# A change to a kernel

A Trainium2 kernel in Tile. Each change is traced through the code before it is run; then its result is given, and at the end why.

## The inputs

From the reference program:

~~~python
D_MODEL = 2048
BATCH = 1
SEQ = 512
DEPTH = 1
CHUNK = 64
LEFT_CHUNKS = 8
BAND = LEFT_CHUNKS + 1
N_HEADS = 16
HEAD_DIM = 64
ATTN_WIDTH = N_HEADS * HEAD_DIM
MAX_REL = 128
POOL_WINDOWS = (2, 4, 8, 16)
N_POOL_GROUPS = len(POOL_WINDOWS)
POOL_WIDTH = D_MODEL // 2
POOL_GROUP = POOL_WIDTH // N_POOL_GROUPS
IN_WIDTH = 3 * ATTN_WIDTH + POOL_WIDTH + 2 * D_MODEL
D_FF = ((8 * D_MODEL + 3 * 256 - 1) // (3 * 256)) * 256
EPS = 1e-6
NEG_INF = -1e30
kernel_name = "hybrid_chunk_attn_pool_gated_block"
_drawn_inputs = setup_inputs
def setup_inputs(seed: int = 0) -> dict:
    key = jax.random.key(seed)
    ks = jax.random.split(key, 16)
    f32 = jnp.float32
    def nrm(k, shape, fan_in):
        return jax.random.normal(k, shape, f32) * (fan_in ** -0.5)
    def gain(k, shape):
        return 1.0 + 0.02 * jax.random.normal(k, shape, f32)
    return {
        "x": jax.random.normal(ks[0], (BATCH, SEQ, D_MODEL), f32),
        "norm_mix": gain(ks[1], (DEPTH, D_MODEL)),
        "w_in": nrm(ks[2], (DEPTH, D_MODEL, IN_WIDTH), D_MODEL),
        "rel_bias": 0.1 * jax.random.normal(ks[3], (DEPTH, N_HEADS, 2 * MAX_REL + 1), f32),
        "pool_w": nrm(ks[4], (DEPTH, N_POOL_GROUPS, POOL_GROUP, POOL_GROUP), POOL_GROUP),
        "pool_scale": gain(ks[5], (DEPTH, POOL_WIDTH)),
        "w_branch_a": nrm(ks[6], (DEPTH, ATTN_WIDTH, D_MODEL), ATTN_WIDTH),
        "w_branch_b": nrm(ks[7], (DEPTH, POOL_WIDTH, D_MODEL), POOL_WIDTH),
        "w_out": nrm(ks[8], (DEPTH, D_MODEL, D_MODEL), D_MODEL),
        "norm_ffn": gain(ks[9], (DEPTH, D_MODEL)),
        "w_gate_up": nrm(ks[10], (DEPTH, D_MODEL, 2 * D_FF), D_MODEL),
        "w_down": nrm(ks[11], (DEPTH, D_FF, D_MODEL), D_FF),
        "norm_final": gain(ks[12], (D_MODEL,)),
    }
def setup_inputs(seed=0):
    import zlib
    import numpy as np
    out = dict(_drawn_inputs(seed))
    spreads = {}
    factors = {'norm_mix': 5.199,
     'rel_bias': 8.0,
     'pool_scale': 5.705,
     'norm_ffn': 14.193,
     'norm_final': 8.448}
    for name, (base, spread) in spreads.items():
        noise = np.random.default_rng([zlib.crc32(name.encode()), seed]).standard_normal(out[name].shape)
        drawn = base * np.exp(spread * noise) if base else spread * noise
        out[name] = __import__('jax').numpy.asarray(drawn.astype(out[name].dtype))
    for name, factor in factors.items():
        out[name] = (out[name] * factor).astype(out[name].dtype)
    return out
~~~

## The kernel

This version passes the check below. Parts that the changes do not touch are left out, as marked.

~~~python
import math
from collections import deque
from contextlib import ExitStack
import concourse.bass as bass
import concourse.tile as tile
from concourse import mybir
from concourse._compat import with_exitstack
from concourse.masks import make_identity
F32 = mybir.dt.float32
F32R = mybir.dt.float32r
AF = mybir.ActivationFunctionType
ALU = mybir.AluOpType
AX = mybir.AxisListType
P = 128
EPS = 1e-6
# ... lines 16 to 32 stand in the diff
    tc: tile.TileContext,
    x: bass.AP,
    norm_mix: bass.AP,
    w_in: bass.AP,
    rel_bias: bass.AP,
    pool_w: bass.AP,
    pool_scale: bass.AP,
    w_branch_a: bass.AP,
    w_branch_b: bass.AP,
    w_out: bass.AP,
    norm_ffn: bass.AP,
    w_gate_up: bass.AP,
    w_down: bass.AP,
    norm_final: bass.AP,
    out: bass.AP,
):
    nc = tc.nc
    _, S, D = x.shape
    NT = S // P
    KD = D // P
    H = rel_bias.shape[1]
    AW = w_branch_a.shape[1]
    DH = AW // H
    KA = AW // P
    PWID = w_branch_b.shape[1]
# ... lines 58 to 72 stand in the diff
        serial[0] += 1
        if pool is not None:
            return pool.tile([P, 512], dt, tag="b", name=f"{name}_{serial[0]}")
        return slots.tile([P, 512], dt, tag="t", name=f"{name}_{serial[0]}")
    def bank(kind):
        serial[0] += 1
        return psum.tile([P, 512], F32, tag=kind, name=f"ps{kind}_{serial[0]}", bufs=3 if kind == "d" else 5)
    mm = nc.tensor.matmul
    units = []
    def rows(w, r0, nk, c0, ncol):
        return w[r0:r0 + nk * P, c0:c0 + ncol].rearrange("(k p) c -> p k c", p=P)
    def add_panel(w, nk, c0, r0=0, cuts=None):
        k = 0
        for n in cuts or [KU] * (nk // KU):
            units.append((rows(w, r0 + k * P, n, c0, CU), n))
            k += n
# ... lines 89 to 117 stand in the diff
        i = state["use"]
        state["use"] += 1
        ready = i + (SPLIT if i >= len(FIRST_CUTS) else 2)
        hi_to(ready)
        if i < len(FIRST_CUTS):
            lo_to(ready)
# ... lines 124 to 130 stand in the diff
    def step():
        now, later[:] = list(later), []
        for fn in now:
            fn()
        since[0] += 1
        if waiting and since[0] >= spacing[0]:
            active.append(waiting.popleft())
            since[0] = 0
        for g in list(active):
            if next(g, "end") == "end":
                active.remove(g)
        for n in behind:
            lo_to(n)
            load_to(n + AHEAD)
        behind.clear()
    def drain():
        while active or waiting or later:
            step()
    def product(ps, wh, wl, ah, al, start, stop):
        mm(ps, wl, ah, start=start, stop=False)
        mm(ps, wh, ah, start=False, stop=False)
        mm(ps, wh, al, start=False, stop=stop)
    def panel(nk, ah, al, evac, before=None, kind="d"):
        banks = [bank(kind), bank(kind)]
        k0, half = 0, 0
        while k0 < nk:
            hi, lo, n = next_unit()
            for oc in range(2):
                if before is not None:
                    before(half)
                half += 1
                for k in range(n):
                    kk = k0 + k
                    c = slice(oc * P, (oc + 1) * P)
                    product(banks[oc], hi[:, k, c], lo[:, k, c], ah[kk], al[kk], kk == 0, kk == nk - 1)
                step()
                if k0 + n == nk:
                    evac(oc, banks[oc])
            k0 += n
    def split(src, name, scale=None, pool=None):
        h = slot(F32R, name + "h", pool)
        l = slot(F32R, name + "l", pool)
        if scale is None:
            nc.scalar.activation(h, src, AF.Copy)
            later.append(lambda: nc.vector.tensor_tensor(l, src, h.bitcast(F32), op=ALU.subtract))
        else:
            nc.scalar.activation(h, src, AF.Copy, scale=scale)
            later.append(lambda: nc.vector.scalar_tensor_tensor(
                l, src, scale, h.bitcast(F32), op0=ALU.mult, op1=ALU.subtract))
        return h, l
    def newton(y, a, t):
        nc.vector.tensor_tensor(t, y, y, op=ALU.mult)
        nc.vector.tensor_tensor(t, t, a, op=ALU.mult)
        nc.vector.tensor_scalar(y, y, -0.5, None, op0=ALU.mult)
        nc.vector.scalar_tensor_tensor(y, t, -3.0, y, op0=ALU.add, op1=ALU.mult)
    NB = AW // CU
    for i in range(NB):
        for part in range(3):
            add_panel(w_in, KD, part * AW + i * CU, cuts=FIRST_CUTS if i == part == 0 else None)
    for i in range(PWID // CU):
        add_panel(w_in, KD, 3 * AW + i * CU)
    GA, GB = 3 * AW + PWID, 3 * AW + PWID + D
    n_blk = D // CU
    b_order = [("g", 0), ("g", 1)] + [x for i in range(n_blk) for x in ((("y", i), ("g", i + 2)))]
    b_order = [x for x in b_order if x[1] < n_blk]
    for what, i in b_order:
        if what == "g":
            add_panel(w_in, KD, GB + i * CU)
        else:
            add_panel(w_branch_b, KB, i * CU)
# ... lines 201 to 239 stand in the diff
        if c != 1:
            load_to(min(AHEAD, c or 1))
    ident = const.tile([P, P], F32, name="ident")
    make_identity(nc, ident)
    warm = slot(mybir.dt.bfloat16, "warm")
# ... lines 245 to 252 stand in the diff
    nc.gpsimd.dma_start(rb_sb[:, 0:2 * MAX_REL + 1], rel_bias[0])
    nc.gpsimd.dma_start(grow2[0:KD], norm_ffn.rearrange("o (k p) -> (o k) p", p=P))
    nc.gpsimd.dma_start(grow2[KD:], pool_scale.rearrange("o (k p) -> (o k) p", p=P))
    w_ps = bank("d")
    for _ in range(WARM):
        mm(w_ps, warm[:, :P], warm, start=True, stop=True)
    gains = const.tile([P, 2 * KD + KB], F32, name="gains")
# ... lines 260 to 266 stand in the diff
        j = k * P - x_cols[c][0]
# ... lines 268 to 288 stand in the diff
            nc.vector.tensor_tensor_reduce(out=junk[:, :x_cols[c][1]], in0=xn[c][:, t], in1=xn[c][:, t], scale=1.0,
                                           scalar=0.0, op0=ALU.mult, op1=ALU.add, accum_out=ssq[:, t, c:c + 1])
            if t % 2:
                yield
    def row_rstd(ss, y, a, tmp):
        nc.vector.tensor_reduce(a, ss, axis=AX.X, op=ALU.add)
        nc.vector.tensor_scalar(a, a, 1.0 / D, EPS, op0=ALU.mult, op1=ALU.add)
        nc.scalar.activation(y, a, AF.Sqrt)
        nc.vector.reciprocal(y, y)
        newton(y, a, tmp)
    def first_norm(then):
        yield
        yield
        for c in range(len(x_cols)):
            yield from squares(c)
        row_rstd(ssq, rstd, small[:, 0], small[:, 1])
        yield
        ps = bank("a")
# ... lines 307 to 309 left out
        ps = bank("a")
# ... lines 311 to 315 left out
    last = 2 * MAX_REL
# ... lines 317 to 321 left out
    def evac_q(pair, ps):
        tmp = slot(F32, "qf")
# ... lines 324 to 327 left out
        def rest():
            nc.vector.tensor_tensor(qa[HIHALF], tmp[LOHALF], qa.bitcast(F32)[LOHALF], op=ALU.subtract)
            nc.vector.tensor_tensor(qb[LOHALF], tmp[HIHALF], qb.bitcast(F32)[HIHALF], op=ALU.subtract)
        later.append(rest)
        Q[2 * pair], Q[2 * pair + 1] = qa, qb
    def evac_k(pair, ps):
        tmp = slot(F32, "kf")
        nc.vector.tensor_tensor(tmp, ps, r_bc, op=ALU.mult)
        ka, kb, kl = slot(F32R, "ka"), slot(F32R, "kb"), slot(F32R, "kl")
# ... lines 337 to 340 left out
        def rest():
            nc.vector.tensor_tensor(kl[LOHALF], tmp[LOHALF], ka.bitcast(F32)[LOHALF], op=ALU.subtract)
            nc.vector.tensor_tensor(kl[HIHALF], tmp[HIHALF], kb.bitcast(F32)[HIHALF], op=ALU.subtract)
# ... lines 344 to 346 left out
    def panel_v(i, pool):
        banks = [bank("d"), bank("d")]
        k0 = 0
        while k0 < KD:
            hi, lo, n = next_unit()
            for b in range(2):
                for k in range(n):
                    kk = k0 + k
                    for t in (2 * b, 2 * b + 1):
                        o = banks[b][:, (t % 2) * CU:(t % 2 + 1) * CU]
                        tok = slice(t * P, (t + 1) * P)
                        first = kk == 0 and t % 2 == 0
                        final = kk == KD - 1
# ... lines 360 to 379 left out
    def attention(h):
        i, pair, odd = h // (CU // DH), h // 2, h % 2
        hh = h % (CU // DH)
# ... lines 383 to 385 left out
        nc.sync.dma_start(bias, bass.AP(tensor=rb_dram.tensor, offset=rb_dram.offset + h * BW + 1,
                                        ap=[[1, P], [1, 512]]))
# ... lines 388 to 390 left out
        ps = {}
        def scores(t):
# ... lines 393 to 397 left out
            tok = slice(t * P, (t + 1) * P)
# ... lines 399 to 467 left out
        done = 0
# ... lines 469 to 483 left out
    def turn_ahead(half):
        for k in X_TURNS.get(half, ()):
            turn_x(k)
    q0 = []
    def q0_evac():
        for m in range(2):
            evac_q(m, q0[m])
            yield
    midpool = ctx.enter_context(ExitStack())
    mid = None
    turn_x(0)
    lo_to(1)
    turn_x(1)
    norm_gen = first_norm(q0_evac)
    active.append(norm_gen)
# ... lines 499 to 505 stand in the diff
            xpool.close()
            mid = midpool.enter_context(tc.tile_pool(name="mid", bufs=N_SLOTS_B, reuse_waits="tile"))
        else:
            panel(KD, XH, XL, lambda oc, ps, i=i: evac_q(2 * i + oc, ps))
            panel(KD, XH, XL, lambda oc, ps, i=i: evac_k(2 * i + oc, ps))
        panel_v(i, mid)
        for h in range(CU // DH):
            waiting.append(attention(i * (CU // DH) + h))
    U = {}
# ... lines 515 to 521 stand in the diff
    YBH, YBL = {}, {}
    def pooling(g):
        w = WINDOWS[g]
        pw = slot(F32, "pw")
        nc.sync.dma_start(pw.rearrange("p (k e) -> p k e", k=2), pool_w[g].rearrange("(k p) e -> p k e", p=P))
        pwh, pwl = split(pw, "pw")
        yield
        dh, dl = [], []
        for j in range(2):
            u = U.pop(2 * g + j)
            prev, sh = u, 1
            while sh < w:
                s = slot(F32, "s")
                nc.vector.tensor_tensor(s[:, sh:], prev[:, sh:], prev[:, :512 - sh], op=ALU.add)
# ... lines 536 to 541 left out
            nc.vector.tensor_tensor(d[:, :w], d[:, :w], u[:, :w], op=ALU.subtract)
            a, b = split(d, "d")
            dh.append(a)
            dl.append(b)
            yield
        yield
        for e in range(2):
            ps = bank("a")
            for k in range(2):
                c = slice(k * 256 + e * P, k * 256 + (e + 1) * P)
                product(ps, pwh[:, c], pwl[:, c], dh[k], dl[k], k == 0, k == 1)
            m = 2 * g + e
            yield
            YBH[m], YBL[m] = split(ps, "yb", gains[:, 2 * KD + m:2 * KD + m + 1], mid)
            yield
# ... lines 557 to 563 stand in the diff
        nc.scalar.activation(SG[m], SG[m], AF.Sigmoid)
    def evac_b(m, ps):
        T[m] = SG.pop(m)
        nc.vector.tensor_tensor(T[m], ps, T[m], op=ALU.mult)
# ... lines 568 to 578 stand in the diff
            if i == 1:
                drain()
        else:
            panel(KB, YBH, YBL, lambda oc, ps, i=i: evac_b(2 * i + oc, ps))
    YAH, YAL = {}, {}
    def split_ya():
        for j in range(KA):
            YAH[j], YAL[j] = split(YA[j], "ya", pool=mid)
            if j % 2:
# ... lines 588 to 740 stand in the diff
def kernel(**inputs):
# ... lines 742 to 748 stand in the diff
        arrays[f"in_{name}"] = a
        args.append(nc.dram_tensor(f"in_{name}", a.shape, mybir.dt.from_np(a.dtype), kind="ExternalInput").ap())
    args.append(nc.dram_tensor("out_0", _OUT, F32, kind="ExternalOutput").ap())
    with tile.TileContext(nc) as tc:
        hybrid_block_kernel(tc, *args)
    r = run_bass_kernel_spmd(nc, [arrays], core_ids=[0])
    return r.results[0]["out_0"]
~~~

## The check

Each version is built for the chip and then run in the instruction-level simulator with its race detector on. The run must end, and the outputs must be finite and agree with the reference within bounds. A version can fail by a data race, a semaphore race, a deadlock, NaN or inf, wrong values, a read of memory that it has not written, or a refusal by the build. The simulator fills memory that was never written with NaN and refuses most reads of bytes that still belong to an earlier tile. Tile gives a tile its slot at its first write; tiles of one tag take their slots in the order in which the code first writes them, while other ready work may be reordered; a deadlock over slots is found when the kernel is built. The race detector takes semaphore waits and drains, with what follows from them, as order. Queue order serves between TensorE's matmuls and transposes, except in the row-tile case below; on another engine it does not order a compute instruction's write after an earlier compute instruction's read, whatever the distance. It also counts as data races, when nothing orders them, two engines on one PSUM bank and 32-partition quadrant, reads included; two matmuls from different row tiles of one tiling mode into one bank and quadrant; and two Pool instructions in which different Q7 cores both read or both write the same 16 partitions, the cores being counted from each operand's start partition. A wait on an engine's compute instruction covers its earlier compute instructions. Most reads of SBUF or PSUM bytes last written under another tensor's name are refused, padding included.

## Change 1, to the kernel above

~~~diff
--- before.py
+++ after.py
@@ -16,17 +16,21 @@
 NEG_INF = -1e30
 MAX_REL = 128
 WINDOWS = (2, 4, 8, 16)
-N_SLOTS = 64
+N_SLOTS = 31
 N_SLOTS_B = 16
 KU = 4
 CU = 256
 AHEAD = 3
 SPLIT = 3
 FIRST_CUTS = (2, 2, 4, 4, 4)
-FF_BLOCKS = (12, 12, 10, 10)
-KT_LAST = 4
-M_EARLY = 10
 WARM = 7
+PRODUCTS = ("P1", "P5", "P6", "P3", "P7", "P2", "P4")
+NP = len(PRODUCTS)
+NPAIR = 4
+N_RAW2 = 6
+N_C = 6
+LOAD_AHEAD = 7
+T_BY_DMA = False
 @with_exitstack
 def hybrid_block_kernel(
     ctx: ExitStack,
@@ -58,15 +62,20 @@
     KB = PWID // P
     F = w_down.shape[1]
     KF = F // P
-    assert S == 512 and DH == 64 and sum(FF_BLOCKS) == KF
+    assert S == 512 and DH == 64
     x = x[0]
     w_in, w_out, w_gate_up, w_down = w_in[0], w_out[0], w_gate_up[0], w_down[0]
     w_branch_a, w_branch_b, pool_w = w_branch_a[0], w_branch_b[0], pool_w[0]
     out = out[0]
     const = ctx.enter_context(tc.tile_pool(name="const", bufs=1))
     stage = ctx.enter_context(tc.tile_pool(name="stage", bufs=1))
-    slots = ctx.enter_context(tc.tile_pool(name="slots", bufs=N_SLOTS))
-    psum = ctx.enter_context(tc.tile_pool(name="psum", bufs=1, space=bass.MemoryType.PSUM))
+    early = ctx.enter_context(ExitStack())
+    const1 = early.enter_context(tc.tile_pool(name="const1", bufs=1))
+    slots = early.enter_context(tc.tile_pool(name="slots", bufs=N_SLOTS))
+    xtiles = ctx.enter_context(ExitStack())
+    xhl = xtiles.enter_context(tc.tile_pool(name="xhl", bufs=2 * KD, side="right"))
+    early_ps = ctx.enter_context(ExitStack())
+    psum = early_ps.enter_context(tc.tile_pool(name="psum", bufs=1, space=bass.MemoryType.PSUM))
     ctx.enter_context(tc.manual_schedule())
     serial = [0]
     def slot(dt=F32, name="t", pool=None):
@@ -89,29 +98,32 @@
         assert k == nk
     state = {"load": 0, "hi": 0, "lo": 0, "use": 0}
     raw_t, hi_t, lo_t, behind = {}, {}, {}, []
+    def staged(kind, i, dt=F32R):
+        return stage.tile([P, KU * CU], dt, tag=kind, name=f"{kind}{i}", bufs=AHEAD if kind == "raw" else SPLIT)
+    def ku(t, nk):
+        return t[:, :nk * CU].rearrange("p (k c) -> p k c", c=CU)
     def load_to(n):
         while state["load"] < min(n, len(units)):
             i = state["load"]
             ap, nk = units[i]
-            raw_t[i] = stage.tile([P, KU, CU], F32, tag="raw", name=f"raw{i}", bufs=AHEAD)
-            nc.sync.dma_start(raw_t[i][:, :nk], ap)
+            raw_t[i] = staged("raw", i, F32)
+            nc.sync.dma_start(ku(raw_t[i], nk), ap)
             state["load"] += 1
     def hi_to(n):
         while state["hi"] < min(n, len(units)):
             i = state["hi"]
-            nk = units[i][1]
+            m = units[i][1] * CU
             load_to(i + 1)
-            hi_t[i] = stage.tile([P, KU, CU], F32R, tag="hi", name=f"hi{i}", bufs=SPLIT)
-            nc.scalar.activation(hi_t[i][:, :nk], raw_t[i][:, :nk], AF.Copy)
+            hi_t[i] = staged("hi", i)
+            nc.scalar.activation(hi_t[i][:, :m], raw_t[i][:, :m], AF.Copy)
             state["hi"] += 1
     def lo_to(n):
         while state["lo"] < min(n, len(units)):
             i = state["lo"]
-            nk = units[i][1]
+            m = units[i][1] * CU
             hi_to(i + 1)
-            lo_t[i] = stage.tile([P, KU, CU], F32R, tag="lo", name=f"lo{i}", bufs=SPLIT)
-            nc.vector.tensor_tensor(lo_t[i][:, :nk], raw_t[i][:, :nk], hi_t[i][:, :nk].bitcast(F32),
-                                    op=ALU.subtract)
+            lo_t[i] = staged("lo", i)
+            nc.vector.tensor_tensor(lo_t[i][:, :m], raw_t[i][:, :m], hi_t[i].bitcast(F32)[:, :m], op=ALU.subtract)
             del raw_t[i]
             state["lo"] += 1
     def next_unit():
@@ -124,7 +136,8 @@
         else:
             behind.append(ready)
         load_to(ready + AHEAD - 1)
-        return hi_t.pop(i), lo_t.pop(i), units[i][1]
+        nk = units[i][1]
+        return ku(hi_t.pop(i), nk), ku(lo_t.pop(i), nk), nk
     active, waiting, later = [], deque(), []
     since = [99]
     spacing = [6]
@@ -201,39 +214,12 @@
     for i in range(n_blk):
         add_panel(w_in, KD, GA + i * CU)
         add_panel(w_branch_a, KA, i * CU)
-    for i in range(n_blk):
-        add_panel(w_out, KD, i * CU)
-    def cuts_of(n):
-        cuts = []
-        while n:
-            m = KU if n > 2 * KU or n == KU or n == 2 * KU else min(KU, (n + 1) // 2)
-            cuts.append(m)
-            n -= m
-        return cuts
-    ff_order = []
-    starts = [sum(FF_BLOCKS[:b]) for b in range(len(FF_BLOCKS))]
-    for b, n in enumerate(FF_BLOCKS):
-        for f in range(0, n, 2):
-            if b == 0 or f > 0:
-                ff_order.append(("gu", b, f))
-        if b + 1 < len(FF_BLOCKS):
-            ff_order.append(("gu", b + 1, 0))
-        ff_order.append(("down", b, 0))
-    for what, b, f in ff_order:
-        if what == "gu":
-            c = (starts[b] + f) * P
-            add_panel(w_gate_up, KD, c)
-            add_panel(w_gate_up, KD, F + c)
-        else:
-            for i in range(D // CU):
-                n = FF_BLOCKS[b] - (KT_LAST if b == len(FF_BLOCKS) - 1 else 0)
-                add_panel(w_down, n, i * CU, starts[b] * P, cuts_of(n))
     x_cols = [(0, 128), (128, 128), (256, 256), (512, 512), (1024, 512), (1536, 512)]
     xpool = ctx.enter_context(ExitStack())
     xn_pool = xpool.enter_context(tc.tile_pool(name="xn", bufs=1, reuse_waits="tile"))
     xn = [xn_pool.tile([P, NT, n], F32, name=f"xn{c}") for c, (f0, n) in enumerate(x_cols)]
-    grow = const.tile([KD, P], F32, name="grow")
-    grow2 = const.tile([KD + KB, P], F32, name="grow2")
+    grow = const1.tile([KD, P], F32, name="grow")
+    grow2 = const1.tile([KD + KB, P], F32, name="grow2")
     nc.sync.dma_start(grow, norm_mix.rearrange("o (k p) -> (o k) p", p=P))
     for c, (f0, n) in enumerate(x_cols):
         nc.sync.dma_start(xn[c], x[:, f0:f0 + n].rearrange("(t p) f -> p t f", p=P))
@@ -245,8 +231,6 @@
     nc.vector.memset(warm, 0.0)
     ones = slot(F32, "ones")[:, :P]
     nc.vector.memset(ones, 1.0)
-    onesr = const.tile([P, P], F32R, name="onesr")
-    nc.vector.tensor_copy(onesr, ones)
     nc.scalar.activation(ones, ones, AF.Copy)
     BW = 640
     rb_sb = slot(F32, "rb")[:H]
@@ -260,7 +244,6 @@
     g_ps = bank("a")
     nc.tensor.transpose(g_ps[:, :KD], grow, ident[:KD, :KD])
     nc.vector.tensor_copy(gains[:, :KD], g_ps[:, :KD])
-    xt_dram = tc.dram_tile([KD, P, 512], F32, name="xt_dram")
     XH, XL = [None] * KD, [None] * KD
     def turn_x(k):
         c = max(c for c, (f0, n) in enumerate(x_cols) if f0 <= k * P)
@@ -268,21 +251,16 @@
         ps = bank("a")
         for t in range(NT):
             nc.tensor.transpose(ps[:, t * P:(t + 1) * P], xn[c][:, t, j:j + P], ident)
-        XH[k], XL[k], xt = slot(F32R, "xh"), slot(F32R, "xl"), slot(F32, "xt")
+        XH[k], XL[k] = (xhl.tile([P, 512], F32R, tag="x", name=f"x{n}{k}") for n in "hl")
+        xt = slot(F32, "xt")
         g = gains[:, k:k + 1]
         nc.scalar.activation(XH[k], ps, AF.Copy, scale=g)
         nc.scalar.activation(xt, ps, AF.Copy)
         nc.vector.scalar_tensor_tensor(XL[k], xt, g, XH[k].bitcast(F32), op0=ALU.mult, op1=ALU.subtract)
-        spills.append((k, xt))
-    spills = []
-    def spill():
-        for k, xt in spills:
-            nc.sync.dma_start(xt_dram[k], xt)
-            yield
     ssq = const.tile([P, NT, len(x_cols)], F32, name="ssq")
-    junk = const.tile([P, 512], F32, name="junk")
-    rstd = const.tile([P, NT], F32, name="rstd")
-    r_bc = const.tile([P, 512], F32, name="r_bc")
+    junk = const1.tile([P, 512], F32, name="junk")
+    rstd = const1.tile([P, NT], F32, name="rstd")
+    r_bc = const1.tile([P, 512], F32, name="r_bc")
     small = const.tile([P, 2, NT], F32, name="small")
     def squares(c):
         for t in range(NT):
@@ -499,7 +477,6 @@
     for i in range(NB):
         if i == 0:
             panel(KD, XH, XL, lambda oc, ps: q0.append(ps), turn_ahead, "a")
-            active.append(spill())
             panel(KD, XH, XL, lambda oc, ps: evac_k(oc, ps))
             for _ in norm_gen:
                 pass
@@ -515,7 +492,7 @@
     def evac_u(m, ps):
         U[m] = slot(F32, "u", mid)
         nc.vector.tensor_tensor(U[m], ps, r_bc, op=ALU.mult)
-    inv_cnt = const.tile([P, len(WINDOWS), 16], F32, name="inv_cnt")
+    inv_cnt = const1.tile([P, len(WINDOWS), 16], F32, name="inv_cnt")
     for g, w in enumerate(WINDOWS):
         for t in range(w):
             nc.gpsimd.memset(inv_cnt[:, g, t:t + 1], 1.0 / (t + 1))
@@ -557,7 +534,8 @@
     for i in range(PWID // CU):
         panel(KD, XH, XL, lambda oc, ps, i=i: evac_u(2 * i + oc, ps))
         active.append(pooling(i))
-    SG, T, MH, ML = {}, {}, {}, {}
+    SG, T = {}, {}
+    m_dram = {}
     def evac_gate(m, ps):
         SG[m] = slot(F32, "sg")
         nc.vector.tensor_tensor(SG[m], ps, r_bc, op=ALU.mult)
@@ -568,11 +546,9 @@
     def evac_a(m, ps):
         s = SG.pop(m)
         nc.vector.tensor_tensor(s, ps, s, op=ALU.mult)
-        nc.vector.tensor_tensor(T[m], T[m], s, op=ALU.add)
-    def merged(ms):
-        for m in ms:
-            MH[m], ML[m] = split(T.pop(m), "m")
-            yield
+        nc.vector.tensor_tensor(s, T.pop(m), s, op=ALU.add)
+        m_dram[m] = tc.dram_tile([P, 512], F32, name=f"m_dram{m}")
+        nc.gpsimd.dma_start(m_dram[m], s)
     for what, i in b_order:
         if what == "g":
             panel(KD, XH, XL, lambda oc, ps, i=i: evac_gate(2 * i + oc, ps))
@@ -588,153 +564,417 @@
                 yield
     for _ in split_ya():
         step()
+    late = ctx.enter_context(ExitStack())
+    pools = {}
+    righted = ctx.enter_context(ExitStack())
+    def forms_pool(which, side):
+        pools[which] = (righted if side == "right" else late).enter_context(
+            tc.tile_pool(name=f"forms{which}", bufs=1, side=side, reuse_waits="tile"))
+    def new_forms(which):
+        serial[0] += 1
+        return {p: pools[which].tile([P, NPAIR, 2, 256], F32R, tag=f"f{p}", name=f"f{p}_{serial[0]}") for p in PRODUCTS}
+    def new_half():
+        serial[0] += 1
+        return pools["half"].tile([P, 2, 2, 512], F32, tag="h", name=f"half_{serial[0]}", bufs=2)
+    def build(forms, h, half):
+        prs = slice(2 * h, 2 * h + 2)
+        a11, a12 = half[:, :, 0, 0:256], half[:, :, 1, 0:256]
+        a21, a22 = half[:, :, 0, 256:512], half[:, :, 1, 256:512]
+        serial[0] += 1
+        s = pools["half"].tile([P, 2, 256], F32, tag="s", name=f"s_{serial[0]}", bufs=1)
+        s3 = pools["half"].tile([P, 2, 256], F32, tag="s3", name=f"s3_{serial[0]}", bufs=1)
+        tt = nc.vector.tensor_tensor
+        plan = [("P1", a11, 1, None), ("P5", s, 1, lambda: tt(s, a22, a21, op=ALU.subtract)),
+                ("P6", s, -1, lambda: tt(s, s, a11, op=ALU.add)),
+                ("P3", s, 1, lambda: tt(s, s, a12, op=ALU.subtract)),
+                ("P7", s3, 1, lambda: tt(s3, a11, a21, op=ALU.subtract)), ("P2", a12, 1, None), ("P4", a22, 1, None)]
+        for p, src, sign, make in plan:
+            if make:
+                make()
+            hi, lo = forms[p][:, prs, 0], forms[p][:, prs, 1]
+            nc.scalar.activation(hi, src, AF.Copy, scale=float(sign))
+            yield
+            if sign > 0:
+                tt(lo, src, hi.bitcast(F32), op=ALU.subtract)
+            else:
+                nc.vector.scalar_tensor_tensor(lo, src, -1.0, hi.bitcast(F32), op0=ALU.mult, op1=ALU.subtract)
+    def load_merged(kb, h):
+        half = new_half()
+        for j in range(4):
+            nc.sync.dma_start(half[:, j // 2, j % 2], m_dram[8 * kb + 4 * h + j])
+        return half
     for i in range(n_blk):
         panel(KD, XH, XL, lambda oc, ps, i=i: evac_gate(2 * i + oc, ps))
         if i == n_blk - 1:
-            active.append(merged(range(M_EARLY, 2 * i)))
+            XH = XL = None
+            xtiles.close()
+            forms_pool("A", "right")
+            pools["half"] = righted.enter_context(tc.tile_pool(name="half", bufs=2, side="right", reuse_waits="tile"))
+            fo = new_forms("A")
+            for h in range(2):
+                active.append(build(fo, h, load_merged(0, h)))
+            spacing[0] = 0
         panel(KA, YAH, YAL, lambda oc, ps, i=i: evac_a(2 * i + oc, ps))
-        if 2 * i < M_EARLY:
-            active.append(merged(range(2 * i, 2 * i + 2)))
-    active.append(merged(range(2 * n_blk - 2, 2 * n_blk)))
-    step()
-    step()
-    step()
-    X1, HH, HL = {}, {}, {}
-    acc = [None]
-    def evac_o(m, ps):
-        xt = slot(F32, "xt", mid)
-        nc.sync.dma_start(xt, xt_dram[m])
-        X1[m] = xt
-        nc.vector.tensor_tensor(xt, ps, xt, op=ALU.add)
-        sq = slot(F32, "sq")
-        nc.scalar.activation(sq, xt, AF.Square)
-        g = gains[:, KD + m:KD + m + 1]
+    drain()
+    midpool.close()
+    early.close()
+    early_ps.close()
+    forms_pool("B", "left")
+    rawp = late.enter_context(tc.tile_pool(name="raw2", bufs=N_RAW2, reuse_waits="tile"))
+    cpools = [late.enter_context(tc.tile_pool(name="c", bufs=N_C, reuse_waits="tile"))]
+    ps2 = late.enter_context(tc.tile_pool(name="psum2", bufs=1, space=bass.MemoryType.PSUM, reuse_waits="tile"))
+    def ctile():
+        serial[0] += 1
+        return cpools[-1].tile([P, 2, 512], F32, tag="c", name=f"c_{serial[0]}")
+    def bank2(kind):
+        serial[0] += 1
+        if kind == "a":
+            return ps2.tile([P, 512], F32, tag="a", name=f"psa_{serial[0]}", bufs=2)
+        return ps2.tile([P, 2, 512], F32, tag=kind, name=f"ps{kind}_{serial[0]}", bufs=2 if kind == "x" else 1)
+    jobs, wunits = [], []
+    class Job:
+        def __init__(self, w, k0, npair, c1, c2, forms, done, acc=None, preload=None):
+            self.w, self.k0, self.npair, self.c, self.forms = w, k0, npair, (c1, c2), forms
+            self.done, self.acc, self.preload = done, acc, preload
+            self.base = len(wunits)
+            self.nh = npair // 2
+            jobs.append(self)
+            for p in PRODUCTS:
+                for h in range(self.nh):
+                    wunits.append((self, p, h))
+            self.raw = {}
+        def quarter(self, s, f, h):
+            r0 = (self.k0 + 4 * h) * P
+            v = self.w[r0:r0 + 4 * P, self.c[f]:self.c[f] + 512]
+            return v.rearrange("(k s p) c -> s p k c", s=2, p=P)[s]
+        def at(self, p, h):
+            return self.base + PRODUCTS.index(p) * self.nh + h
+    loads = []
+    def plan_loads():
+        for j in jobs:
+            for h in range(j.nh):
+                loads.append((j.at("P1", h), j, "11", h))
+                loads.append((j.at("P5", h) - (4 if T_BY_DMA else 0), j, "t1" if T_BY_DMA else "12", h))
+                loads.append((j.at("P6", h), j, "22", h))
+                if T_BY_DMA:
+                    loads.append((j.at("P7", h) - 4, j, "t3", h))
+                loads.append((j.at("P2", h), j, "21", h))
+        loads.sort(key=lambda x: x[0])
+    def rawtile(j, q, h):
+        serial[0] += 1
+        name = f"r{q}_{serial[0]}"
+        if q == ("t1" if T_BY_DMA else "11"):
+            t = stage.tile([P, KU * CU], F32, tag="raw", name=name, bufs=AHEAD)
+        else:
+            t = rawp.tile([P, KU * CU], F32, tag="r", name=name)
+        j.raw[q, h] = t
+        return t
+    def wide(t):
+        return t.rearrange("p (k c) -> p k c", c=512)
+    def load2_to(n):
+        while loads and loads[0][0] <= n:
+            _, j, q, h = loads.pop(0)
+            t = rawtile(j, q, h)
+            s, f = {"11": (0, 0), "12": (0, 1), "21": (1, 0), "22": (1, 1), "t1": (0, 0), "t3": (1, 1)}[q]
+            nc.sync.dma_start(wide(t), j.quarter(s, f, h))
+            if q[0] == "t":
+                nc.gpsimd.dma_start(wide(t), j.quarter(0, 1, h), accum_op=ALU.add)
+    st2 = {"t": 0, "hi": 0, "lo": 0}
+    def source(i):
+        j, p, h = wunits[i]
+        a = ("t1" if T_BY_DMA else "11") if p in ("P5", "P6") else "11"
+        q = {"P1": "11", "P5": a, "P6": a, "P3": "22", "P7": "t3" if T_BY_DMA else "12", "P2": "21", "P4": "21"}[p]
+        return j.raw[q, h]
+    def t_to(n):
+        while st2["t"] < min(n, len(wunits)):
+            i = st2["t"]
+            j, p, h = wunits[i]
+            r = {q: t for (q, hh), t in j.raw.items() if hh == h}
+            run = r.get("t1", r.get("11"))
+            if p == "P5" and not T_BY_DMA:
+                nc.vector.tensor_tensor(run, run, r["12"], op=ALU.add)
+            elif p == "P6":
+                nc.vector.tensor_tensor(run, run, r["22"], op=ALU.add)
+            elif p == "P7" and not T_BY_DMA:
+                nc.vector.tensor_tensor(r["12"], r["12"], r["22"], op=ALU.add)
+            elif p == "P4":
+                nc.vector.tensor_tensor(r["21"], r["21"], run, op=ALU.add)
+            st2["t"] += 1
+    def hi2_to(n):
+        while st2["hi"] < min(n, len(wunits)):
+            i = st2["hi"]
+            t_to(i + 1)
+            hi_t[-1 - i] = staged("hi", f"w{i}")
+            nc.scalar.activation(hi_t[-1 - i], source(i), AF.Copy)
+            st2["hi"] += 1
+    def lo2_to(n):
+        while st2["lo"] < min(n, len(wunits)):
+            i = st2["lo"]
+            hi2_to(i + 1)
+            lo_t[-1 - i] = staged("lo", f"w{i}")
+            nc.vector.tensor_tensor(lo_t[-1 - i], source(i), hi_t[-1 - i].bitcast(F32), op=ALU.subtract)
+            st2["lo"] += 1
+    TOK = (slice(0, P), slice(P, 2 * P))
+    def run_job(j):
+        forms = j.forms
+        X = Y = Z = None
+        a = p5 = u2 = None
+        for n, p in enumerate(PRODUCTS):
+            if p == "P1":
+                X = ps = bank2("x")
+            elif p == "P5":
+                Y = ps = bank2("y")
+            elif p == "P2":
+                Z = ps = bank2("y")
+            else:
+                ps = Y if p == "P3" else X
+            for h in range(j.nh):
+                i = j.base + n * j.nh + h
+                load2_to(i + LOAD_AHEAD)
+                t_to(i + SPLIT + 1)
+                hi2_to(i + SPLIT)
+                hi, lo = wide(hi_t.pop(-1 - i)), wide(lo_t.pop(-1 - i))
+                for t in range(2):
+                    for k in range(2):
+                        fh, fl = forms[p][:, 2 * h + k, 0, TOK[t]], forms[p][:, 2 * h + k, 1, TOK[t]]
+                        first = p in ("P1", "P5", "P2") and h == 0 and k == 0
+                        last = h == j.nh - 1 and k == 1
+                        mm(ps[:, t], fh, lo[:, k], start=first, stop=False, skip_group_check=True)
+                        mm(ps[:, t], fh, hi[:, k], start=False, stop=False, skip_group_check=True)
+                        mm(ps[:, t], fl, hi[:, k], start=False, stop=last, skip_group_check=True)
+                if h == j.nh - 1:
+                    if p == "P1":
+                        a = ctile()
+                        nc.scalar.activation(a, X, AF.Copy)
+                        if j.acc:
+                            nc.gpsimd.dma_start(a, j.acc["11"], accum_op=ALU.add)
+                    elif p == "P5":
+                        p5 = ctile()
+                        nc.scalar.activation(p5, Y, AF.Copy, scale=-1.0)
+                        if j.acc:
+                            nc.gpsimd.dma_start(p5, j.acc["22"], accum_op=ALU.add)
+                    elif p == "P6":
+                        u2 = ctile()
+                        nc.scalar.activation(u2, X, AF.Copy, scale=-1.0)
+                    elif p == "P3":
+                        nc.vector.tensor_tensor(u2, u2, Y, op=ALU.subtract)
+                        if j.acc:
+                            nc.gpsimd.dma_start(u2, j.acc["12"], accum_op=ALU.add)
+                        j.done("12", u2)
+                    elif p == "P7":
+                        nc.vector.tensor_tensor(p5, p5, X, op=ALU.subtract)
+                        j.done("22", p5)
+                        if j.acc:
+                            c21 = ctile()
+                            nc.sync.dma_start(c21, j.acc["21"])
+                    elif p == "P2":
+                        nc.vector.tensor_tensor(a, a, Z, op=ALU.add)
+                        j.done("11", a)
+                    elif p == "P4":
+                        if j.acc:
+                            nc.vector.tensor_tensor(c21, c21, X, op=ALU.add)
+                        else:
+                            c21 = ctile()
+                            nc.scalar.activation(c21, X, AF.Copy)
+                        j.done("21", c21)
+                step()
+                lo2_to(i + SPLIT)
+    def tok2(ap, th, c0):
+        return ap[th * 256:(th + 1) * 256, c0:c0 + 512].rearrange("(t p) c -> p t c", p=P)
+    BLK = ("11", "12", "21", "22")
+    x1p = {(p, b): tc.dram_tile([P, 2, 512], F32, name=f"x1p{p}{b}") for p in range(2) for b in BLK}
+    x1d = {(p, b): tc.dram_tile([P, 2, 512], F32, name=f"x1d{p}{b}") for p in range(2) for b in BLK}
+    ssq1 = const.tile([P, NT, 4], F32, name="ssq1")
+    sq = const.tile([P, 512], F32, name="sq")
+    r2 = const.tile([P, NT], F32, name="r2")
+    fin = const.tile([P, 2, NT], F32, name="fin")
+    halves = {}
+    def turned(src, th, half, scale):
+        for c2 in range(2):
+            ps = bank2("a")
+            for c in range(2):
+                for t in range(2):
+                    nc.tensor.transpose(ps[:, (2 * c + t) * P:(2 * c + t + 1) * P],
+                                        src[:, t, (2 * c2 + c) * P:(2 * c2 + c + 1) * P], ident)
+            yield
+            o = half[:, c2, :, th * 256:(th + 1) * 256]
+            v = ps.rearrange("p (s n) -> p s n", s=2)
+            if scale is None:
+                nc.scalar.activation(o, v, AF.Copy)
+            else:
+                for s in range(2):
+                    nc.scalar.activation(o[:, s], v[:, s], AF.Copy, scale=scale(2 * c2 + s))
+    def x1_ready(p, b, c):
+        th, fb = int(b[0]) - 1, int(b[1]) - 1
+        nc.gpsimd.dma_start(x1d[p, b], c)
+        yield
+        for t in range(2):
+            nc.scalar.activation(sq, c[:, t], AF.Square,
+                                 accum_out=ssq1[:, 2 * th + t, 2 * p + fb:2 * p + fb + 1])
+            yield
+        if (p, fb) not in halves:
+            halves[p, fb] = new_half()
+        m0 = KD + p * 8 + fb * 4
+        yield from turned(c, th, halves[p, fb], lambda n: gains[:, m0 + n:m0 + n + 1])
+    def wait_then(n, g):
+        for _ in range(n):
+            yield
+        yield from g
+    def in_turn(*gs):
+        for g in gs:
+            yield from g
+    def o_done(kb, p):
+        ready = set()
+        def done(b, c):
+            if kb == 0:
+                nc.gpsimd.dma_start(x1p[p, b], c)
+                return
+            ready.add(b)
+            active.append(wait_then(4 if b == "12" else 2, x1_ready(p, b, c)))
+            if b == "21":
+                gu_forms[p] = new_forms("A") if p == 0 else None
+                active.append(wait_then(8, build_gu(p)))
+        return done
+    gu_forms = {}
+    def build_gu(p):
+        if gu_forms[p] is None:
+            gu_forms[p] = new_forms("B")
+        for h in range(2):
+            yield from build(gu_forms[p], h, halves.pop((p, h)))
+    def second_norm():
+        row_rstd(ssq1, r2, fin[:, 0], fin[:, 1])
+        yield
+    NG = F // 512
+    gp = {(p, b): tc.dram_tile([P, 2, 512], F32, name=f"gp{p}_{b}") for p in range(NG) for b in BLK}
+    hid = {}
+    def hidden(p, th, gate, up):
+        for t in range(2):
+            nc.scalar.activation(gate[:, t], gate[:, t], AF.Silu, scale=r2[:, 2 * th + t:2 * th + t + 1])
+        yield
+        for t in range(2):
+            nc.vector.scalar_tensor_tensor(up[:, t], up[:, t], r2[:, 2 * th + t:2 * th + t + 1], gate[:, t],
+                                           op0=ALU.mult, op1=ALU.mult)
+            yield
+        yield
+        if p not in hid:
+            hid[p] = new_half()
+        yield from turned(up, th, hid[p], None)
+        if th == 1:
+            yield from build_down(p)
+    def g_done(kb, p):
+        got = {}
+        def done(b, c):
+            if kb == 0:
+                nc.gpsimd.dma_start(gp[p, b], c)
+                return
+            got[b] = c
+            if b == "11":
+                active.append(hidden(p, 0, got["11"], got["12"]))
+            elif b == "21":
+                active.append(hidden(p, 1, got["21"], got["22"]))
+        return done
+    d_forms = {}
+    def build_down(p):
+        b, h = p // 2, p % 2
+        if b not in d_forms:
+            d_forms[b] = new_forms("B" if b == n_down - 1 else "A")
+        yield from build(d_forms[b], h, hid.pop(p))
+    n_down = (NG + 1) // 2
+    ssq2 = const.tile([P, NT, 4], F32, name="ssq2")
+    r3 = const.tile([P, 2, NT], F32, name="r3")
+    def d_done(b, p):
+        def done(blk, c):
+            if b < n_down - 1:
+                nc.gpsimd.dma_start(x1d[p, blk], c, accum_op=ALU.add)
+            else:
+                last_done(p, blk, c)
+        return done
+    ys = {}
+    def last_done(p, blk, c):
+        th, fb = int(blk[0]) - 1, int(blk[1]) - 1
+        ys[p, blk] = y = c
         def rest():
-            if acc[0] is None:
-                acc[0] = sq
+            for t in range(2):
+                col = ssq2[:, 2 * th + t, 2 * p + fb:2 * p + fb + 1]
+                nc.scalar.activation(sq, y[:, t], AF.Square, accum_out=col)
+                f0 = p * 1024 + fb * 512
+                nc.gpsimd.tensor_tensor(y[:, t], y[:, t], gf[:, f0:f0 + 512], op=ALU.mult)
+                yield
+        if p == 1 and blk in ("11", "21"):
+            active.append(in_turn(rest(), store(th)))
+        else:
+            active.append(wait_then(3 if blk == "12" else 0, rest()))
+    def store(th):
+        r = fin[:, 0, 2 * th:2 * th + 2]
+        ss = ssq2[:, 2 * th:2 * th + 2]
+        row_rstd(ss, r, r3[:, 0, 2 * th:2 * th + 2], r3[:, 1, 2 * th:2 * th + 2])
+        yield
+        for t in range(2):
+            for n in range(4):
+                p, fb = n // 2, n % 2
+                y = ys[p, BLK[2 * th + fb]][:, t]
+                o = out[(2 * th + t) * P:(2 * th + t + 1) * P, n * 512:(n + 1) * 512]
+                rr = fin[:, 0, 2 * th + t:2 * th + t + 1]
+                if n % 2 == 0:
+                    nc.vector.tensor_scalar(y, y, rr, None, op0=ALU.mult)
+                    nc.sync.dma_start(o, y)
+                else:
+                    nc.scalar.activation(y, y, AF.Copy, scale=rr)
+                    nc.scalar.dma_start(o, y)
+            yield
+    order = [("o", kb, p) for kb in range(2) for p in range(2)] + [("g", 0, p) for p in range(NG)]
+    for p in range(NG):
+        order.append(("g", 1, p))
+        if p >= 2 and p % 2 == 0 and p < NG - 1:
+            order += [("d", p // 2 - 1, 0), ("d", p // 2 - 1, 1)]
+    order += [("d", b, p) for b in (n_down - 2, n_down - 1) for p in range(2)]
+    for what, b, p in order:
+        if what == "o":
+            acc = {k: tok2(x, int(k[0]) - 1, p * 1024 + (int(k[1]) - 1) * 512) for k in BLK}
+            if b == 1:
+                acc = {k: x1p[p, k] for k in BLK}
+            Job(w_out, 8 * b, NPAIR, p * 1024, p * 1024 + 512, None, o_done(b, p), acc)
+        elif what == "g":
+            acc = {k: gp[p, k] for k in BLK} if b else None
+            Job(w_gate_up, 8 * b, NPAIR, p * 512, F + p * 512, None, g_done(b, p), acc)
+        else:
+            npair = min(NPAIR, (KF - 8 * b) // 2)
+            acc = {k: x1d[p, k] for k in BLK} if b == n_down - 1 else None
+            Job(w_down, 8 * b, npair, p * 1024, p * 1024 + 512, None, d_done(b, p), acc)
+    plan_loads()
+    o_forms = {0: fo}
+    def build_o1():
+        o_forms[1] = new_forms("B")
+        for h in range(2):
+            yield from build(o_forms[1], h, load_merged(1, h))
+    load2_to(LOAD_AHEAD - 2)
+    lo2_to(SPLIT - 1)
+    for n, (what, b, p) in enumerate(order):
+        j = jobs[n]
+        if what == "o":
+            if (b, p) == (0, 0):
+                active.append(build_o1())
+            j.forms = o_forms[b]
+        elif what == "g":
+            if (b, p) == (0, 0):
+                active.append(wait_then(14, second_norm()))
+            if b == 0:
+                j.forms = gu_forms[0]
             else:
-                nc.vector.tensor_tensor(acc[0], acc[0], sq, op=ALU.add)
-        later.append(rest)
-        HH[m], HL[m] = split(xt, "h2", g)
-    for i in range(n_blk):
-        panel(KD, MH, ML, lambda oc, ps, i=i: evac_o(2 * i + oc, ps))
-    MH = ML = None
-    r2 = const.tile([P, 512], F32, name="r2")
-    def second_norm():
-        yield
-        yield
-        ah, al = split(acc[0], "acc")
-        yield
-        ps = bank("a")
-        mm(ps, onesr, al, start=True, stop=False)
-        mm(ps, onesr, ah, start=False, stop=True)
-        yield
-        var, tmp = slot(F32, "var"), slot(F32, "tmp")
-        nc.vector.tensor_scalar(var, ps, 1.0 / D, EPS, op0=ALU.mult, op1=ALU.add)
-        nc.scalar.activation(r2, var, AF.Sqrt)
-        yield
-        nc.vector.reciprocal(r2, r2)
-        newton(r2, var, tmp)
-    waiting.append(second_norm())
-    DHH, DHL, SIL = {}, {}, {}
-    def evac_g(f, ps):
-        s = slot(F32, "sil")
-        nc.vector.tensor_tensor(s, ps, r2, op=ALU.mult)
-        nc.scalar.activation(s, s, AF.Silu)
-        SIL[f] = s
-    def evac_up(f, ps):
-        s = SIL.pop(f)
-        t = slot(F32, "up")
-        nc.vector.tensor_tensor(t, ps, r2, op=ALU.mult)
-        nc.vector.tensor_tensor(t, t, s, op=ALU.mult)
-        DHH[f], DHL[f] = split(t, "hid")
-    n_ch = D // 512
-    ssq2 = const.tile([P, NT, n_ch + 1], F32, name="ssq2")
-    fin = const.tile([P, NT, 3], F32, name="fin")
-    WH, WL, Y = {}, {}, {}
-    k_last = KF - KT_LAST
-    def last_weights():
-        raw = {}
-        order = [(k, c) for c in range(n_ch) for k in range(KT_LAST)]
-        def load(j):
-            if j < len(order):
-                k, c = order[j]
-                raw[j] = slot(F32, "wl")
-                nc.sync.dma_start(raw[j], w_down[(k_last + k) * P:(k_last + k + 1) * P, c * 512:(c + 1) * 512])
-        load(0)
-        load(1)
-        yield
-        for j, kc in enumerate(order):
-            load(j + 2)
-            WH[kc], WL[kc] = split(raw.pop(j), "w")
-            yield
-    def finish_chunk(c):
-        yield
-        pool = mid if c else None
-        for t in range(NT):
-            ps = bank("a")
-            for j in range(4):
-                nc.tensor.transpose(ps[:, j * P:(j + 1) * P], X1[4 * c + j][:, t * P:(t + 1) * P], ident)
-            Y[c, t] = slot(F32, "y", pool)
-            nc.scalar.activation(Y[c, t], ps, AF.Copy)
-            yield
-    def evac_d(m, ps, final):
-        nc.vector.tensor_tensor(X1[m], ps, X1[m], op=ALU.add)
-        if final and m % 4 == 3:
-            active.append(finish_chunk(m // 4))
-    for what, b, f in ff_order:
-        if what == "gu":
-            f0 = starts[b] + f
-            panel(KD, HH, HL, lambda oc, ps, f0=f0: evac_g(f0 + oc, ps))
-            panel(KD, HH, HL, lambda oc, ps, f0=f0: evac_up(f0 + oc, ps))
-            continue
-        final = b == len(FF_BLOCKS) - 1
-        if final:
-            active.append(last_weights())
-        fs = range(starts[b], k_last if final else starts[b] + FF_BLOCKS[b])
-        ah, al = [DHH[f] for f in fs], [DHL[f] for f in fs]
-        for i in range(n_blk):
-            panel(len(ah), ah, al, lambda oc, ps, i=i, final=final: evac_d(2 * i + oc, ps, final))
-    gf = []
-    for j in range(2):
-        g = stage.tile([P, KU, CU], F32, tag="raw", name=f"gf{j}", bufs=AHEAD)
-        nc.sync.dma_start(g.rearrange("p k c -> p (k c)"),
-                          bass.AP(tensor=norm_final.tensor, offset=norm_final.offset + j * KU * CU,
-                                  ap=[[0, P], [1, KU * CU]]))
-        gf.append(g.rearrange("p k c -> p (k c)"))
-    def evac_y(t, n, c0, nc_, ps):
-        y = Y[c0 // 512, t][:, c0 % 512:c0 % 512 + nc_]
-        nc.vector.tensor_tensor(y, ps[:, :nc_], y, op=ALU.add)
-        nc.scalar.activation(junk[:, :nc_], y, AF.Square, accum_out=ssq2[:, t, n:n + 1])
-        yg = slot(F32, "yg")[:, :nc_]
-        nc.gpsimd.tensor_tensor(yg, y, gf[c0 // 1024][:, c0 % 1024:c0 % 1024 + nc_], op=ALU.mult)
-        return yg
-    def store(t, pieces, ys):
-        r = fin[:, t, 0:1]
-        row_rstd(ssq2[:, t, :len(pieces)], r, fin[:, t, 1:2], fin[:, t, 2:3])
-        for n, (c0, nc_) in enumerate(pieces):
-            o = out[t * P:(t + 1) * P, c0:c0 + nc_]
-            if n % 2 == 0:
-                nc.vector.tensor_scalar(ys[n], ys[n], r, None, op0=ALU.mult)
-                nc.sync.dma_start(o, ys[n])
-            else:
-                nc.scalar.activation(ys[n], ys[n], AF.Copy, scale=r)
-                nc.scalar.dma_start(o, ys[n])
-    for t in range(NT):
-        tok = slice(t * P, (t + 1) * P)
-        pieces = [(c * 512, 512) for c in range(n_ch)]
-        if t == NT - 1:
-            pieces[-1:] = [(D - 512, 256), (D - 256, 256)]
-        ys = []
-        for n, (c0, nc_) in enumerate(pieces):
-            ps = bank("d")
-            c, f = c0 // 512, slice(c0 % 512, c0 % 512 + nc_)
-            for k in range(KT_LAST):
-                ah, al = DHH[k_last + k][:, tok], DHL[k_last + k][:, tok]
-                product(ps[:, :nc_], ah, al, WH[k, c][:, f], WL[k, c][:, f], k == 0, k == KT_LAST - 1)
-            step()
-            ys.append(evac_y(t, n, c0, nc_, ps))
-        store(t, pieces, ys)
+                j.forms = gu_forms[1]
+        else:
+            if b == n_down - 1 and p == 0:
+                while active:
+                    step()
+                righted.close()
+                ypool = late.enter_context(tc.tile_pool(name="y", bufs=8, reuse_waits="tile", side="right"))
+                gf = ypool.tile([P, D], F32, name="gf", bufs=1)
+                nc.gpsimd.dma_start(gf, bass.AP(tensor=norm_final.tensor, offset=norm_final.offset, ap=[[0, P], [1, D]]))
+                cpools.append(ypool)
+            j.forms = d_forms[b]
+        run_job(j)
+    while active or later:
+        step()
 _INS = ["x", "norm_mix", "w_in", "rel_bias", "pool_w", "pool_scale", "w_branch_a", "w_branch_b",
         "w_out", "norm_ffn", "w_gate_up", "w_down", "norm_final"]
 _OUT = (1, 512, 2048)
@@ -742,7 +982,7 @@
     import numpy as np
     import concourse.bacc as bacc
     from concourse.bass_utils import run_bass_kernel_spmd
-    nc = bacc.Bacc("TRN2", target_bir_lowering=False, num_devices=1)
+    nc = bacc.Bacc("TRN2", target_bir_lowering=False, num_devices=1, dynamic_dma_scratch_size=2048)
     arrays, args = {}, []
     for name in _INS:
         a = np.ascontiguousarray(inputs[name])
~~~

### Trace

1. Diff, in order.
- Constants: `N_SLOTS` 64→31; Strassen-type `PRODUCTS`, `NPAIR`, `N_RAW2`, `N_C`, `LOAD_AHEAD` are new.
- Pools: `const1`, `slots` and `psum` become closable; `xhl` on the right side holds 32 tiles.
- Staging: `raw`, `hi` and `lo` become flat [128, 1024] tiles seen through `ku`.
- The units of w_out, w_gate_up and w_down, the `xt_dram` spill and `onesr` go.
- `evac_a` stores the merged rows to `m_dram`.
- The tail is rewritten: `forms`, `half`, `build`, `Job`, `load2_to`, `t_to`, `hi2_to`, `lo2_to`, `run_job`, the norms, hidden activations and output.
- Host: `dynamic_dma_scratch_size=2048`.

2. Late SBUF space, in bytes per partition: stage 9×4096 = 36864, forms A 7×8192 = 57344, half 2×8192+2048+2048 = 20480, forms B 57344, raw2 6×4096 = 24576, c 24576. The sum is 221184. The visible const tiles add about 3 KiB (ident 512, `sq` 2048, small ones). With 2 KiB of scratch in place of 16 KiB, the Trainium skill's 224 KiB active leaves 227328. It fits on the printed lines.

3. PSUM late: `x` 2 tiles of 2 banks, `y` 1 of 2, `a` 2 of 1, which makes 8 banks. Each `ps[:, t]` is one bank, and each start flag falls on the first matmul into that bank. The Trainium skill says a matmul without the first flag adds where the bits are set, so P6, P7 and P4 add into X after P1. The ACT and DVE reads between them do not change the bits. Closed.

4. Is the algebra right? The forms are P1 a11; P5 a22−a21; P6 −(a11−a21+a22); P3 a11−a12−a21+a22; P7 a11−a21; P2 a12; P4 a22. The intended weights are B11; B11+B12; S = B11+B12+B22; B22; B12+B22; B21; S+B21. C11 = P1+P2. `u2` = −(P1+P6)−(P5+P3) reduces to A11·B12+A12·B22. `p5` = −P5−(P1+P6+P7) reduces to A21·B12+A22·B22. X at the end is A21·B11+A22·B21. All four blocks are right, provided each product reads its intended weight.

5. Slots: in the two `build(fo, h, ...)` generators, tag `s` has one buffer and both run interleaved. Does s of h=1 block s of h=0? The first write of the second waits for the first's release, and the first's remaining work (P6 add, P3 subtract) does not depend on the second. Other ready work may go ahead, so no cycle is printed.
The same holds for `half` with 2 buffers: `build_gu(0)` reads (0,1) until about 35 steps after job (1,0) began, while the half (1,0) is written near step 31. Those reads do not depend on that write. What `manual_schedule` does to this freedom is not printed, so some risk stays.

6. Who alters the raw weights in place? `t_to` does: P5 `tensor_tensor(run, run, r["12"], op=ALU.add)`, P6 adds `r["22"]` to the same `run`, P7 turns r12 into r12+r22, and P4 adds `run` to r21. P1 reads `11` through `source`, which returns the same tile `run`. So P1's hi and lo must be emitted before P5's add, P5's before P6's, and P2's before P4's.
In iteration i of `run_job`: `t_to(i + SPLIT + 1)` with SPLIT = 3 emits adds through index i+3. Only then does `hi2_to(i + SPLIT)` emit hi through i+2, and after the step `lo2_to(i + SPLIT)` emits lo through i+2. When add i+3 is emitted, hi and lo stand at i+1.

7. Ordinary job, npair 4, `nh` = 2, 14 units: P1 at 0,1; P5 at 2,3; P6 at 4,5; P2 at 10,11; P4 at 12,13. Add index j spoils the source of index j−2. At i=0, after the initial `lo2_to(2)`, hi and lo of 0 and 1 exist, and `t_to(4)` then does adds 2 and 3. At i=1, add 4 comes while lo reaches 2, so P5's h=0 reading is already out. At i=9, add 12 comes while lo reaches 10, so P2's is out. The distance of 2 is exactly enough.

8. The last down jobs: D_FF = (17151 // 768)·256 = 22·256 = 5632, so KF = 44, NG = 11, `n_down` = 6. For b = 5, `npair = min(NPAIR, (KF - 8 * b) // 2)` = min(4, 2) = 2, and `self.nh = npair // 2` = 1. The job has 7 units: P1 at B, P5 at B+1, P6 at B+2, P3 at B+3, P7 at B+4, P2 at B+5, P4 at B+6. Add j now spoils the source of j−1. Does anything emit hi and lo earlier here?
At i = B−2 (the previous job's end, or the preceding short job), `t_to(B+2)` emits add B+1: run = B11+B12. Hi and lo stand at index B−1. Then `hi2_to(B+1)` emits the hi of P1 from `r["11"]`, which is already B11+B12, and lo follows with the same source.
At i = B−1, add B+2 puts B22 into run before P5's hi at B+1, so P5 reads S. At i = B+3, add B+6 makes r21 = B21+S before `hi2_to(B+6)` takes P2 at B+5.
No line guards on `nh`; `t_to` has only the index bound. Tile keeps the emitted order of this write and read, so the wrong content is ordered rather than racing.

9. Effect: for the last four k-tiles, C11 becomes A11·(B11+B12)+A12·(B21+S) in place of A11·B11+A12·B21, and `u2`, `p5` and `c21` no longer cancel. Both p = 0 and p = 1 are touched, every column, and the result feeds `last_done` and the output. Four of 44 contraction tiles carry errors as large as their own contribution, far above rounding. The values stay finite, since every byte read has been loaded.

10. Remaining places: the raw loads of `12`, `22` and `21` precede their adds, with LOAD_AHEAD 7 against 3. `gf` is loaded after `righted.close()`, and `reuse_waits="tile"` is set on `ypool`. GpSimd touches only SBUF in `rest()`. The accumulating DMAs run on GpSimd, where the Trainium skill requires them, and on tracked tiles. No earlier certain fault shows.

11. Weighing: the slot interleaving of step 5 is a possible deadlock only if ready work cannot pass a blocked first write. The `nh` = 1 look-ahead of step 8 corrupts the last two jobs on every schedule. The run should end with finite but wrong outputs.

Verdict before the run: it gives wrong values (chance of passing: 5 in 100).

### Result

The version deadlocked.

~~~text
DeadlockException: Deadlock detected!
Tile s_644_7423 (needed by I-7442, InstTensorTensor from kernel.py::587) is waiting for a slot of tag 's' of pool 'half' (bufs=1); all of that tag's slots are held by s_643_7420.
If the tiles on a line above must be live at the same time, raise bufs= for their tag or give some of them another tag.
  line 992, in kernel: with tile.TileContext(nc) as tc:
~~~

## Trying a fix

`s_644` is the scratch of the h=1 build and waits for `s_643` of h=0. Both generators advance in each `step()`: h=0 writes `s` for P5 and yields, then h=1 writes its own before h=0's P6 and P3 uses. DVE keeps that order, so the release sits behind the waiter. The new twin append set it off; space forbids more buffers, so the builds must follow one another. The same slip recurs. Counted from job (o,1,0), half (1,0) is written at step 31, while (0,1) is read until 35 and its P1 low form comes after matmul 29. `build_down(2)` reuses forms A at step 19, ahead of d(0,1)'s reads at 28 to 41. Step 8's early add needs its look-ahead cut.

~~~diff
--- before.py
+++ after.py
@@ -612,6 +612,8 @@
             pools["half"] = righted.enter_context(tc.tile_pool(name="half", bufs=2, side="right", reuse_waits="tile"))
             fo = new_forms("A")
-            for h in range(2):
-                active.append(build(fo, h, load_merged(0, h)))
+            def build_o0():
+                for h in range(2):
+                    yield from build(fo, h, load_merged(0, h))
+            active.append(build_o0())
             spacing[0] = 0
         panel(KA, YAH, YAL, lambda oc, ps, i=i: evac_a(2 * i + oc, ps))
@@ -732,5 +734,4 @@
                 i = j.base + n * j.nh + h
                 load2_to(i + LOAD_AHEAD)
-                t_to(i + SPLIT + 1)
                 hi2_to(i + SPLIT)
                 hi, lo = wide(hi_t.pop(-1 - i)), wide(lo_t.pop(-1 - i))
@@ -834,5 +835,5 @@
             if b == "21":
                 gu_forms[p] = new_forms("A") if p == 0 else None
-                active.append(wait_then(8, build_gu(p)))
+                active.append(wait_then(4, build_gu(p)))
         return done
     gu_forms = {}
@@ -840,5 +841,5 @@
         if gu_forms[p] is None:
             gu_forms[p] = new_forms("B")
-        for h in range(2):
+        for h in (1, 0):
             yield from build(gu_forms[p], h, halves.pop((p, h)))
     def second_norm():
@@ -861,5 +862,5 @@
         yield from turned(up, th, hid[p], None)
         if th == 1:
-            yield from build_down(p)
+            yield from wait_then(18 if p in range(2, NG - 1, 2) else 0, build_down(p))
     def g_done(kb, p):
         got = {}
~~~

One build at a time leaves `s` free. With h=1 first from step 17, the builds end at 24 and 31, before the new halves are written. Even `build_down` starts at 37, so each form is written after its last old read. Each add now follows the high and low split of the index before, enough for `nh` = 1. No space is added. The same-step handover at 31 and unseen slot limits remain the risks. Chance of passing: 66 in 100.

The patched version passed the check.

The pass confirms that the patched version builds and computes correctly; it was not run on a chip. The patch cures the fault for the check. It gives up the overlap of the paired builds and the early `build_down` of even groups. No run tested the forms, half and look-ahead hunks alone. In the try, steps 19, 28 to 41 and 37 count from job (g,1,2), not (o,1,0). Its "space forbids more buffers" is not shown for tag `s`: by step 2's figures about 3 KiB stay free late, and one more `s` buffer takes 2048 bytes; the left-out lines leave the earlier phase open. A third `half` buffer of 8192 bytes would not fit. The waits 4 and 18 stay fixed counts that hold only for this job order.

## Why change 1 failed

The deciding rule comes from the code and the message together: under `tc.manual_schedule()` a tile's first write must not be emitted ahead of those uses of the slot's holder that stand later on the same engine, or that wait for work that does. That ready work cannot pass it there is inferred from the message. In the kernel before the change, no one-buffer scratch tile was shared by generators taking turns on the printed lines.

Step 8 has its own rule. Tile keeps the emitted order of an in-place add and a read of the same tile, so the add must follow the high and low split of the index whose source it spoils. With `nh` = 1 that is the index just before. In the patched version only `hi2_to` calls `t_to`, so add j follows both splits of j−1.

The forms obey the same order: a matmul emitted before the low form's write cannot wait for it.

On a chip. The build stops while the instructions are being ordered, so no program exists and nothing reaches a chip.

The trace in hindsight. Step 5 went wrong. It found the pair and the one-buffer tag, then closed with "Other ready work may go ahead, so no cycle is printed". The kernel prints `ctx.enter_context(tc.manual_schedule())`, which step 5 mentioned and left open. Writing out two turns of both generators would have shown the order.

Its second paragraph rests on the same assumption. By its own count the half (1,0) is first written near step 31, before the last reads near step 35, with two buffers for the tag. "The same holds" did not clear it. The first build stopped before reaching it.

Step 10's "No earlier certain fault shows" is false, and step 11 ranked the deadlock as only possible. Neither counted the forms: by the code, `build_gu(0)` writes the P1 low form of h=1 after the matmuls of job (g,0,0) that read it, and `build_down(2)` rewrites forms A while d(0,1) still has to read them.

Steps 6 to 9 recount correctly. No run showed that fault, since the build stopped first and the patched version no longer has the early adds. Step 2's sum, 221184 bytes, is right for the pools it lists.

To carry over. When generators that take turns share a tag under `manual_schedule`, write out the emitted order step by step. Check that no use of a tile stands behind the first write of the one that takes its slot, on the same engine or through a chain of waits, and that every write of a form precedes its reader. Freedom to reorder should not be assumed there.
